# First-round expert gather on the tensor engine: token-block-outer accumulation across two PSUM banks, with reordered waits and filler matmuls

A Trainium2 kernel in raw Bass, reviewed for correctness before it was run.

## The reference

~~~python
import math
import jax
import jax.numpy as jnp
from jax import lax
import numpy as np
D_MODEL = 1024
BATCH = 1
SEQ = 256
DEPTH = 1
DEC_BATCH = 8
DEC_SEQ = 1
PAST_LEN = 256
PAGE_SIZE = 128
N_HEADS = 16
N_KV_HEADS = 8
HEAD_DIM = 64
ATT_WIDTH = N_HEADS * HEAD_DIM
KV_WIDTH = N_KV_HEADS * HEAD_DIM
Q_BLOCK = 128
FORGET_BIAS_INIT = 3.0
SSM_EXPAND = 2
D_INNER = SSM_EXPAND * D_MODEL
SSM_HEAD_DIM = 64
SSM_HEADS = D_INNER // SSM_HEAD_DIM
SSM_GROUPS = 4
D_STATE = 128
CONV_WIDTH = 4
CONV_DIM = D_INNER + 2 * SSM_GROUPS * D_STATE
SSD_CHUNK = 128
N_EXPERTS = 16
N_EXPERT_GROUPS = 4
EXPERTS_PER_GROUP = N_EXPERTS // N_EXPERT_GROUPS
TOP_K = 2
D_FF_EXPERT = D_MODEL // 2
IN_SIZES = (ATT_WIDTH, KV_WIDTH, KV_WIDTH, N_HEADS, D_INNER, CONV_DIM, SSM_HEADS, D_MODEL, D_MODEL)
IN_DIM = ATT_WIDTH + 2 * KV_WIDTH + N_HEADS + D_INNER + CONV_DIM + SSM_HEADS + 2 * D_MODEL
EPS = 1e-6
kernel_name = 'fox_ssd_gated_moe_adaln_decode_step'
def _block(n, size):
    return size if n % size == 0 else n
def split_cols(p, sizes):
    out, o = [], 0
    for s in sizes:
        out.append(p[..., o:o + s])
        o += s
    return out
def rms_norm(x, g):
    xf = x.astype(jnp.float32)
    y = xf * lax.rsqrt(jnp.mean(xf * xf, axis=-1, keepdims=True) + EPS)
    return y.astype(x.dtype) * g
def forgetting_attention(q, cf_q, qpos, k, v, cf_k):
    b, lq = q.shape[0], q.shape[1]
    lk = k.shape[1]
    r = N_HEADS // N_KV_HEADS
    blk = _block(lq, Q_BLOCK)
    nb = lq // blk
    qb = q.reshape(b, nb, blk, N_KV_HEADS, r, HEAD_DIM).transpose(1, 0, 2, 3, 4, 5)
    cqb = cf_q.reshape(b, nb, blk, N_KV_HEADS, r).transpose(1, 0, 3, 4, 2)
    pb = qpos.reshape(nb, blk)
    ck = cf_k.reshape(b, lk, N_KV_HEADS, r).transpose(0, 2, 3, 1)
    kpos = jnp.arange(lk)
    scale = HEAD_DIM ** -0.5
    def one_block(args):
        qi, ci, pi = args
        s = jnp.einsum('bqgrd,bkgd->bgrqk', qi, k).astype(jnp.float32) * scale
        s = s + ci[..., :, None] - ck[..., None, :]
        s = jnp.where(kpos[None, :] <= pi[:, None], s, -jnp.inf)
        p = jax.nn.softmax(s, axis=-1).astype(v.dtype)
        return jnp.einsum('bgrqk,bkgd->bqgrd', p, v)
    o = lax.map(one_block, (qb, cqb, pb))
    return o.transpose(1, 0, 2, 3, 4, 5).reshape(b, lq, ATT_WIDTH)
def ssd_scan(xs, dt, a, bm, cm, s0, chunk):
    b, l, g, r, p = xs.shape
    nc = l // chunk
    ch = lambda t: t.reshape((b, nc, chunk) + t.shape[2:])
    xd = ch(xs * dt[..., None])
    acs = jnp.cumsum(ch(dt * a), axis=2)
    bm, cm = ch(bm), ch(cm)
    tri = jnp.tril(jnp.ones((chunk, chunk), dtype=bool))[:, :, None, None]
    seg = acs[:, :, :, None] - acs[:, :, None, :]
    lmat = jnp.exp(jnp.where(tri, seg, -jnp.inf))
    cb = jnp.einsum('bctgn,bcsgn->bctsg', cm, bm)
    y_diag = jnp.einsum('bctsg,bctsgr,bcsgrp->bctgrp', cb, lmat, xd)
    decay_end = jnp.exp(acs[:, :, -1:] - acs)
    st = jnp.einsum('bcsgn,bcsgr,bcsgrp->cbgrpn', bm, decay_end, xd)
    cdec = jnp.exp(acs[:, :, -1]).transpose(1, 0, 2, 3)
    def step(s, inp):
        st_c, d_c = inp
        return s * d_c[..., None, None] + st_c, s
    s_fin, s_prev = lax.scan(step, s0, (st, cdec))
    y_off = jnp.einsum('bctgn,bctgr,cbgrpn->bctgrp', cm, jnp.exp(acs), s_prev)
    return (y_diag + y_off).reshape(b, l, g, r, p), s_fin
def mamba2_branch(z, xbc, dtr, ssm0, conv0, w):
    b, l = xbc.shape[0], xbc.shape[1]
    r = SSM_HEADS // SSM_GROUPS
    f32 = jnp.float32
    xa = jnp.concatenate([conv0.astype(xbc.dtype), xbc], axis=1)
    conv = w['conv_b'] + sum(xa[:, i:i + l] * w['conv_w'][i] for i in range(CONV_WIDTH))
    conv_new = xa[:, xa.shape[1] - (CONV_WIDTH - 1):]
    u = jax.nn.silu(conv)
    xs, bm, cm = split_cols(u, (D_INNER, SSM_GROUPS * D_STATE, SSM_GROUPS * D_STATE))
    xs = xs.reshape(b, l, SSM_GROUPS, r, SSM_HEAD_DIM).astype(f32)
    bm = bm.reshape(b, l, SSM_GROUPS, D_STATE).astype(f32)
    cm = cm.reshape(b, l, SSM_GROUPS, D_STATE).astype(f32)
    dt = jax.nn.softplus(dtr.astype(f32) + w['dt_bias'].astype(f32)).reshape(b, l, SSM_GROUPS, r)
    a = -jnp.exp(w['a_log'].astype(f32)).reshape(SSM_GROUPS, r)
    s0 = ssm0.astype(f32).reshape(b, SSM_GROUPS, r, SSM_HEAD_DIM, D_STATE)
    y, s_fin = ssd_scan(xs, dt, a, bm, cm, s0, _block(l, SSD_CHUNK))
    y = y + w['d_skip'].astype(f32).reshape(SSM_GROUPS, r)[..., None] * xs
    y = y.reshape(b, l, D_INNER) * jax.nn.silu(z.astype(f32))
    yg = y.reshape(b, l, SSM_GROUPS, D_INNER // SSM_GROUPS)
    yg = yg * lax.rsqrt(jnp.mean(yg * yg, axis=-1, keepdims=True) + EPS)
    y = yg.reshape(b, l, D_INNER).astype(z.dtype) * w['g_ssm']
    s_new = s_fin.reshape(b, SSM_HEADS, SSM_HEAD_DIM, D_STATE).astype(z.dtype)
    return y, s_new, conv_new
def grouped_moe(h, w_router, b_router, w_gate, w_up, w_down):
    shp = h.shape
    t = h.reshape(-1, shp[-1])
    f32 = jnp.float32
    logits = (t @ w_router).astype(f32) + b_router.astype(f32)
    probs = jax.nn.softmax(logits, axis=-1)
    pg = probs.reshape(-1, N_EXPERT_GROUPS, EXPERTS_PER_GROUP)
    gsel = jnp.argmax(jnp.max(pg, axis=-1), axis=-1)
    pin = jnp.take_along_axis(pg, gsel[:, None, None], axis=1)[:, 0]
    vals, idx = lax.top_k(pin, TOP_K)
    wts = vals / jnp.sum(vals, axis=-1, keepdims=True)
    eid = gsel[:, None] * EXPERTS_PER_GROUP + idx
    comb = jnp.sum(jax.nn.one_hot(eid, N_EXPERTS, dtype=f32) * wts[..., None], axis=1)
    act = jax.nn.silu(jnp.einsum('td,edf->tef', t, w_gate)) * jnp.einsum('td,edf->tef', t, w_up)
    act = act * comb.astype(act.dtype)[..., None]
    y = jnp.einsum('tef,efd->td', act, w_down)
    return y.reshape(shp)
def layer(x, c, past, ssm0, conv0, w, w_router, b_router):
    b, l = x.shape[0], x.shape[1]
    mod = jax.nn.silu(c) @ w['w_mod'] + w['b_mod']
    sh1, sc1, gt1, sh2, sc2, gt2 = [m[:, None, :] for m in jnp.split(mod, 6, axis=-1)]
    h = rms_norm(x, w['g_norm1']) * (1 + sc1) + sh1
    proj = h @ w['w_in']
    q, k, v, fl, z, xbc, dtr, ga, gb = split_cols(proj, IN_SIZES)
    q = rms_norm(q.reshape(b, l, N_HEADS, HEAD_DIM), w['g_q'])
    k = rms_norm(k.reshape(b, l, N_KV_HEADS, HEAD_DIM), w['g_k'])
    v = v.reshape(b, l, N_KV_HEADS, HEAD_DIM)
    logf = jax.nn.log_sigmoid(fl.astype(jnp.float32) + w['b_f'].astype(jnp.float32))
    if past is None:
        k_all, v_all, lf_all = k, v, logf
    else:
        k_all = jnp.concatenate([past[0].astype(k.dtype), k], axis=1)
        v_all = jnp.concatenate([past[1].astype(v.dtype), v], axis=1)
        lf_all = jnp.concatenate([past[2].astype(jnp.float32), logf], axis=1)
    cf = jnp.cumsum(lf_all, axis=1)
    qpos = (k_all.shape[1] - l) + jnp.arange(l)
    o_att = forgetting_attention(q, cf[:, cf.shape[1] - l:], qpos, k_all, v_all, cf)
    y_ssm, ssm_new, conv_new = mamba2_branch(z, xbc, dtr, ssm0, conv0, w)
    m = jax.nn.sigmoid(ga) * (o_att @ w['w_pa']) + jax.nn.sigmoid(gb) * (y_ssm @ w['w_pb'])
    x = x + gt1 * (m @ w['w_o'])
    h2 = rms_norm(x, w['g_norm2']) * (1 + sc2) + sh2
    x = x + gt2 * grouped_moe(h2, w_router, b_router, w['w_gate'], w['w_up'], w['w_down'])
    return x, (k, v, logf.astype(x.dtype), ssm_new, conv_new)
def setup_inputs(seed: int = 0) -> dict:
    key = jax.random.key(seed)
    ks = iter(jax.random.split(key, 48))
    f32 = jnp.float32
    n_pages = PAST_LEN // PAGE_SIZE
    n_pool = (DEC_BATCH * n_pages * 5 + 3) // 4
    def nrm(shape, scale):
        return jax.random.normal(next(ks), shape, f32) * scale
    x_prompt = nrm((BATCH, SEQ, D_MODEL), 1.0)
    x_sample = nrm((DEC_BATCH, DEC_SEQ, D_MODEL), 1.0)
    cache_k = nrm((DEPTH, n_pool, PAGE_SIZE, N_KV_HEADS, HEAD_DIM), 1.0)
    cache_v = nrm((DEPTH, n_pool, PAGE_SIZE, N_KV_HEADS, HEAD_DIM), 1.0)
    cache_logf = jax.nn.log_sigmoid(FORGET_BIAS_INIT + nrm((DEPTH, n_pool, PAGE_SIZE, N_HEADS), 1.0))
    state_ssm = nrm((DEPTH, DEC_BATCH, SSM_HEADS, SSM_HEAD_DIM, D_STATE), 0.1)
    state_conv = nrm((DEPTH, DEC_BATCH, CONV_WIDTH - 1, CONV_DIM), 1.0)
    perm = jax.random.permutation(next(ks), n_pool)
    page_table = perm[:DEC_BATCH * n_pages].reshape(DEC_BATCH, n_pages).astype(jnp.int32)
    c_prompt = nrm((BATCH, D_MODEL), 1.0)
    c_sample = nrm((DEC_BATCH, D_MODEL), 1.0)
    w_mod = nrm((DEPTH, D_MODEL, 6 * D_MODEL), 0.5 * D_MODEL ** -0.5)
    b_mod = nrm((DEPTH, 6 * D_MODEL), 0.02)
    g_norm1 = 1.0 + nrm((DEPTH, D_MODEL), 0.05)
    g_norm2 = 1.0 + nrm((DEPTH, D_MODEL), 0.05)
    w_in = nrm((DEPTH, D_MODEL, IN_DIM), D_MODEL ** -0.5)
    b_f = FORGET_BIAS_INIT + nrm((DEPTH, N_HEADS), 0.5)
    g_q = 1.0 + nrm((DEPTH, HEAD_DIM), 0.05)
    g_k = 1.0 + nrm((DEPTH, HEAD_DIM), 0.05)
    conv_w = nrm((DEPTH, CONV_WIDTH, CONV_DIM), CONV_WIDTH ** -0.5)
    conv_b = nrm((DEPTH, CONV_DIM), 0.02)
    dt0 = jnp.exp(jax.random.uniform(next(ks), (DEPTH, SSM_HEADS), f32, math.log(1e-3), math.log(1e-1)))
    dt_bias = dt0 + jnp.log(-jnp.expm1(-dt0))
    a_log = jnp.log(jax.random.uniform(next(ks), (DEPTH, SSM_HEADS), f32, 1.0, 16.0))
    d_skip = 1.0 + nrm((DEPTH, SSM_HEADS), 0.1)
    g_ssm = 1.0 + nrm((DEPTH, D_INNER), 0.05)
    w_pa = nrm((DEPTH, ATT_WIDTH, D_MODEL), ATT_WIDTH ** -0.5)
    w_pb = nrm((DEPTH, D_INNER, D_MODEL), D_INNER ** -0.5)
    w_o = nrm((DEPTH, D_MODEL, D_MODEL), D_MODEL ** -0.5)
    w_router = nrm((D_MODEL, N_EXPERTS), D_MODEL ** -0.5)
    b_router = nrm((N_EXPERTS,), 0.01)
    w_gate = nrm((DEPTH, N_EXPERTS, D_MODEL, D_FF_EXPERT), D_MODEL ** -0.5)
    w_up = nrm((DEPTH, N_EXPERTS, D_MODEL, D_FF_EXPERT), D_MODEL ** -0.5)
    w_down = nrm((DEPTH, N_EXPERTS, D_FF_EXPERT, D_MODEL), D_FF_EXPERT ** -0.5)
    return {'x_prompt': x_prompt, 'x_sample': x_sample, 'cache_k': cache_k, 'cache_v': cache_v,
            'cache_logf': cache_logf, 'state_ssm': state_ssm, 'state_conv': state_conv,
            'page_table': page_table, 'c_prompt': c_prompt, 'c_sample': c_sample,
            'w_mod': w_mod, 'b_mod': b_mod, 'g_norm1': g_norm1, 'g_norm2': g_norm2, 'w_in': w_in,
            'b_f': b_f, 'g_q': g_q, 'g_k': g_k, 'conv_w': conv_w, 'conv_b': conv_b,
            'dt_bias': dt_bias, 'a_log': a_log, 'd_skip': d_skip, 'g_ssm': g_ssm,
            'w_pa': w_pa, 'w_pb': w_pb, 'w_o': w_o, 'w_router': w_router, 'b_router': b_router,
            'w_gate': w_gate, 'w_up': w_up, 'w_down': w_down}
def reference(x_prompt, x_sample, cache_k, cache_v, cache_logf, state_ssm, state_conv, page_table,
              c_prompt, c_sample, w_mod, b_mod, g_norm1, g_norm2, w_in, b_f, g_q, g_k, conv_w, conv_b,
              dt_bias, a_log, d_skip, g_ssm, w_pa, w_pb, w_o, w_router, b_router, w_gate, w_up, w_down):
    bp = x_prompt.shape[0]
    db = x_sample.shape[0]
    yp, ys = x_prompt, x_sample
    kp, vp, lp, sp, cp = [], [], [], [], []
    kq, vq, lq, sq, cq = [], [], [], [], []
    for l in range(DEPTH):
        w = dict(w_mod=w_mod[l], b_mod=b_mod[l], g_norm1=g_norm1[l], g_norm2=g_norm2[l], w_in=w_in[l],
                 b_f=b_f[l], g_q=g_q[l], g_k=g_k[l], conv_w=conv_w[l], conv_b=conv_b[l],
                 dt_bias=dt_bias[l], a_log=a_log[l], d_skip=d_skip[l], g_ssm=g_ssm[l],
                 w_pa=w_pa[l], w_pb=w_pb[l], w_o=w_o[l], w_gate=w_gate[l], w_up=w_up[l], w_down=w_down[l])
        ssm_zero = jnp.zeros((bp, SSM_HEADS, SSM_HEAD_DIM, D_STATE), x_prompt.dtype)
        conv_zero = jnp.zeros((bp, CONV_WIDTH - 1, CONV_DIM), x_prompt.dtype)
        yp, st = layer(yp, c_prompt, None, ssm_zero, conv_zero, w, w_router, b_router)
        kp.append(st[0]); vp.append(st[1]); lp.append(st[2]); sp.append(st[3]); cp.append(st[4])
        past = (cache_k[l][page_table].reshape(db, -1, N_KV_HEADS, HEAD_DIM),
                cache_v[l][page_table].reshape(db, -1, N_KV_HEADS, HEAD_DIM),
                cache_logf[l][page_table].reshape(db, -1, N_HEADS))
        ys, st = layer(ys, c_sample, past, state_ssm[l], state_conv[l], w, w_router, b_router)
        kq.append(st[0]); vq.append(st[1]); lq.append(st[2]); sq.append(st[3]); cq.append(st[4])
    return (yp, ys,
            jnp.stack(kp), jnp.stack(vp), jnp.stack(lp), jnp.stack(sp), jnp.stack(cp),
            jnp.stack(kq), jnp.stack(vq), jnp.stack(lq), jnp.stack(sq), jnp.stack(cq))
_drawn_inputs = setup_inputs
def setup_inputs(seed=0):
    import zlib
    import numpy as np
    out = dict(_drawn_inputs(seed))
    spreads = {}
    factors = {'g_q': 6.185, 'b_router': 4.135}
    for name, (base, spread) in spreads.items():
        noise = np.random.default_rng([zlib.crc32(name.encode()), seed]).standard_normal(out[name].shape)
        drawn = base * np.exp(spread * noise) if base else spread * noise
        out[name] = jnp.asarray(drawn.astype(out[name].dtype))
    for name, factor in factors.items():
        out[name] = (out[name] * factor).astype(out[name].dtype)
    return out
~~~

## The kernel before

This version passed the check below.

Parts that the change does not touch are left out, as marked.

~~~python
import concourse.bass as bass
from concourse import mybir
from contextlib import ExitStack
F32 = mybir.dt.float32
BF16 = mybir.dt.bfloat16
I32 = mybir.dt.int32
ALU = mybir.AluOpType
ACT = mybir.ActivationFunctionType
AX = mybir.AxisListType
D = 1024
NP, NS = 256, 8
T = NP + NS
NC = NS + 1
KD = D // 128
NH, NKV, HD = 16, 8, 64
PAGE, NPG = 128, 2
KVW = NKV * HD
DI, SH, SG, NST = 2048, 32, 4, 128
CD = DI + 2 * SG * NST
NCB = CD // 128
NXB = DI // 128
HB = SH + NH
NE, EPG, NG, FF = 16, 4, 4, 512
EPS = 1e-6
COL_K, COL_V, COL_F = D, D + KVW, D + 2 * KVW
COL_Z = COL_F + NH
COL_X = COL_Z + DI
COL_DT = COL_X + CD
COL_G = COL_DT + SH
IN_DIM = COL_G + 2 * D
TOK = [(0, 128), (128, 128), (256, NS)]
TURN = (0, 2, 4, 6, 1, 3, 5, 7)
SW = 256
SLOT = KD * SW
NSLOT = 6
NBANK = 7
BLK = 64
XW = 3 + NP + 4 * NS
XO = XW - 3
def build(nc, t):
    ctx = ExitStack()
    with ctx:
        def sb(name, shape, dt=F32):
            return ctx.enter_context(nc.sbuf_tensor(name, shape, dt))
        def sem(name):
            return ctx.enter_context(nc.semaphore(name))
# ... lines 47 to 104 left out
        ARENA = 14848
# ... lines 106 to 203 left out
        banks = [ctx.enter_context(nc.psum_tensor(f"bank{i}", [128, 512], F32)) for i in range(8)]
# ... lines 205 to 258 left out
        NOBANK = {"ss", "sm", "ssm", "ys", "sc", "lg", "lgt", "zs"}
# ... lines 260 to 427 left out
        samp_gated = sem("combined_samples_gated")
        samp_read = sem("combined_samples_read")
        samp_added = sem("combined_samples_added")
        dve_step = sem("dve_step")
# ... lines 432 to 448 left out
        def filled(eng, j):
            b, n = bank_of[j]
            eng.wait_ge(bank_filled[b], n)
            return banks[b]
        def release(eng, ins, j):
            b, n = bank_of[j]
# ... lines 455 to 477 left out
        NPAIR = NE // 2
# ... lines 479 to 481 left out
        NMS = len(half) + 1
# ... lines 483 to 497 left out
        def comb_bank(c):
            return banks[(0, 1, 5, 6)[c % 4]]
        block = ctx.enter_context(nc.Block())
        @block.sync
        def _(sp):
# ... lines 503 to 575 left out
            load_half(13)
            filled_by(("hx", 2, 1))
            load_half(17)
            sp.wait_ge(rows_out, 80)
            sp.wait_ge(xf_filled, 3)
            load_half(18)
            load_half(19)
# ... lines 583 to 595 left out
            for j in late:
                a, f, (t0, n) = j[1], j[2], TOK[j[1]]
                read_out(sp, j)
                dst = t["y_prompt"].rearrange("o q d -> (o q) d")[t0:t0 + n] if a < 2 else \
                    t["y_sample"].rearrange("b o d -> (b o) d")
                sp.dma_start(dst[:, 512 * f:512 * f + 512], yout[0:n, a, 512 * f:512 * f + 512]).then_inc(o_y, 16)
# ... lines 602 to 607 left out
        def _(pool):
# ... lines 609 to 672 left out
            pool.wait_ge(bank_filled[bk], use)
            for kind, cache in enumerate((ck, cv)):
                for b in range(NS):
                    if kind == 0 and b == 4:
                        pool.wait_ge(rows_out, 16)
                        score_bias(0)
# ... lines 679 to 739 left out
            def fetch(r, j):
                pool.wait_ge(idx_ready, r * NPAIR + (j + 1))
                pool.wait_ge(xf_filled, (r * NPAIR + j) * 2 + 1)
                pool.sem_inc(rows_may_move, 1)
                pool.indirect_dma_start(xrow, None, h2_d, bass.IndirectOffsetOnAxis(idx[:, j:j + 1], 0),
# ... lines 745 to 754 left out
        def _(act):
# ... lines 756 to 792 left out
            act.wait_ge(consts, 3)
            for a, (t0, n) in enumerate(TOK):
                link(fn(xsq[0:n, :], xin[0:n, a, :], ACT.Square, accum_out=sm2[0:n, a:a + 1]))
            link(fn(sm2[:, 4:6], sm2[:, 0:2], ACT.Sqrt, bias=epsc[:], scale=1.0 / D), sq_ready)
            link(fn(sm2[0:NS, 6:7], sm2[0:NS, 2:3], ACT.Sqrt, bias=epsc[0:NS], scale=1.0 / D), sq_ready)
            for j in jobs:
# ... lines 799 to 803 left out
                ps = filled(act, j) if k in ("mod", "ssq", "q", "k", "qn", "kn", "v", "kt", "vt", "pt", "o2", "xbc",
                                             "sk", "sp", "so", "ct", "bs", "bt", "s1", "fs", "z", "g", "yp", "yn",
                                             "shr", "hx") else None
                if k == "mod":
                    release(act, fn(mrow, ps[:, 0:SW], ACT.Copy), j)
# ... lines 809 to 843 left out
                elif k in ("kt", "vt"):
                    a, (t0, n) = j[1], TOK[j[1]]
                    o, kind = (ktok[a][0:n, 0:KVW], "k") if k == "kt" else (vtok[0:n, a, :], "v")
                    release(act, fn(o, ps[0:n, :], ACT.Copy), j)
                    dst = t[f"{kind}_prompt" if a < 2 else f"{kind}_sample"].rearrange("o b q h d -> (o b q) (h d)")
                    act.dma_start(dst[t0:t0 + n, :] if a < 2 else dst, o).then_inc(o_k if k == "kt" else o_small, 16)
                elif k == "s":
                    p = j[2]
                    act.wait_ge(s_max, 2 * j[1] + p + 1)
                    for q, (lo, hi) in enumerate(((0, 128), (128, 384))):
                        link(fn(pb[:, p, lo:hi], pb[:, p, lo:hi], ACT.Exp, bias=sm2[:, 4 * p + q:4 * p + q + 1],
                                accum_out=sm2[:, 4 * p + 2 + q:4 * p + 3 + q]), s_exp if q else act_step)
# ... lines 856 to 902 left out
                elif k == "ab":
                    a, b = j[1], j[2]
                    if a == 1:
                        filled(act, j)
                        if b >= 3:
                            filled(act, ("y", 1, b - 3))
                        link(fn(ce[:, b % 3, :], banks[bank_of[j][0]][:], ACT.Exp), et_ready)
                    read_out(act, j)
                    link(fn(wd[:, b % 3, :], wd[:, b % 3, :], ACT.Exp), seg_exp)
# ... lines 912 to 929 left out
                elif k == "ssm":
# ... lines 931 to 936 left out
                    for c in range(NXB):
                        if b and c % 8 == 0:
                            act.wait_ge(st_new, 2 * b - 1 + c // 8)
                        ins = fn(bx[:, NST * c:NST * c + NST], bc[:, b, 0, :], ACT.Copy, scale=xdt[:, c, b:b + 1])
# ... lines 941 to 956 left out
                elif k == "o":
                    i = j[1]
                    if i == 0:
                        act.sem_inc(xf_read, 2)
                        act.sem_inc(out_ready, 1)
                        act.sem_inc(samp_read, 1)
                        act.wait_ge(gsc_ready, 1)
                        act.wait_ge(rows_out, 32)
                        act.dma_start(shq, sh_d.rearrange("o (q c) -> (o q) c", c=KD)).then_inc(shq_in, 16)
                    act.wait_ge(x_new, i + 1)
                    fn(hT[:, i, 0:NP], xT[:, i, 0:NP], ACT.Copy, scale=gsc[:, i, NS:NC]).then_inc(xgp_ready, 1)
                    act.wait_ge(xs_new, i + 1)
                    if i >= 4:
                        act.wait_ge(lg_done, (i - 4) // 2 + 1)
                    fn(sqr[:, i % 4, :], xT[:, i, :], ACT.Square).then_inc(sq2_ready, 1)
                elif k == "hx":
                    a, f, (t0, n) = j[1], j[2], TOK[j[1]]
                    act.wait_ge(rstd_ready, 2)
                    rows = h2tok[a].rearrange("s (k p) -> s k p", k=KD)[:, :, 64 * f:64 * f + 64]
                    release(act, fn(rows, ps[0:n, :].rearrange("s (p k) -> s k p", k=KD), ACT.Copy, scale=rstd[0:n, a:a + 1]), j)
                    if f == 1:
                        act.dma_start(h2_d[t0:t0 + n, :], h2tok[a]).then_inc(rows_out, 16)
                elif k == "lgt":
                    act.wait_ge(lg_done, 4)
# ... lines 981 to 989 left out
            def gathered(it, h):
                act.wait_ge(xf_filled, it * 2 + (h + 2))
                for q in range(4):
                    c = 4 * h + q
                    ins = fn(xg[:, c, :], banks[5 + h][:, 128 * q:128 * q + 128], ACT.Identity, bias=shq[:, c:c + 1])
                ins.then_inc(xf_read, 1)
            def put_out(it):
                for q in range(2):
                    act.wait_ge(down_done, it * 2 + (q + 1))
                    act.wait_ge(comb_filled, it * 8 + 1)
                    fn(outs[:, 512 * q:512 * q + 512], banks[2 + q][:], ACT.Copy).then_inc(out_ready, 1)
            def samples_of(it):
                act.wait_ge(samp_added, it + 1)
                for c in range(KD):
                    act.wait_ge(comb_read, it * 8 + (c + 9))
                    fn(ysb[:, c, :], comb_bank(c)[:, NP:T], ACT.Copy).then_inc(samp_read, 1)
            def pair(r, j):
                it = r * NPAIR + j
                act.wait_ge(gate_done, it + 1)
                act.wait_ge(act_ready, it + 1)
                fn(gact, banks[0][:], ACT.Silu).then_inc(silu_ready, 1)
                if j + 1 < NPAIR:
                    for h in range(2):
# ... lines 1013 to 1015 left out
                act.wait_ge(actT_done, it + 1)
                fn(aT.rearrange("p k s -> p (k s)"), banks[4][:], ACT.Copy).then_inc(actT_ready, 1)
                if j:
                    samples_of(r * NPAIR + (j - 1))
# ... lines 1020 to 1025 left out
            def finish():
                for j in late[0::2]:
                    ps, (a, f), n = filled(act, j), j[1:], TOK[j[1]][1]
                    release(act, fn(yout[0:n, a, 512 * f:512 * f + 512], ps[0:n, :], ACT.Copy), j)
            act.wait_ge(shq_in, 16)
# ... lines 1031 to 1042 left out
        def _(dve):
# ... lines 1044 to 1051 left out
            def normed():
                link(gain(8, 48))
                for c in range(KD):
                    v.scalar_tensor_tensor(u[:, c, 0:NP], xT[:, c, 0:NP], gsc[:, c, NS:NC], rs[:, 0, 0:NP],
                                           ALU.mult, ALU.mult).then_inc(hs_ready, 1)
                hs = hT[:, :, NP:T]
                link(v.tensor_tensor(hs, xT[:, :, NP:T], gsc[:, :, 0:NS], ALU.mult))
                link(v.tensor_tensor(hs, hs, rs[:, 0:1, NP:T].to_broadcast([128, KD, NS]), ALU.mult))
            def weigh(a, b):
# ... lines 1061 to 1069 left out
            def select(r, j):
                v.tensor_tensor(sel.rearrange("p a (e s) -> p a e s", e=2),
                                iota[:].unsqueeze(1).unsqueeze(1).to_broadcast([128, 3, 2, BLK]),
                                rk1[:, :, 2 * j:2 * j + 2].unsqueeze(3).to_broadcast([128, 3, 2, BLK]),
# ... lines 1074 to 1085 left out
            for j in jobs:
# ... lines 1087 to 1109 left out
                elif k == "xt":
                    ps, a, f, (t0, n) = filled(dve, j), j[1], j[2], TOK[j[1]]
                    release(dve, v.tensor_copy(xT[:, 4 * f:4 * f + 4, t0:t0 + n],
                                               ps[:, 0:4 * n].rearrange("p (q t) -> p q t", q=4)), j)
                    if a == 2 and f == 1:
                        dve.wait_ge(sq_ready, 2)
                        link(v.reciprocal(sm2[:, 8:10], sm2[:, 4:6]))
                        link(v.reciprocal(sm2[0:NS, 10:11], sm2[0:NS, 6:7]))
                        for b, (t0, n) in enumerate(TOK):
                            v.tensor_scalar(rdiag[0:n, b, 0:n], ident[0:n, 0:n], sm2[0:n, 8 + b:9 + b], None, ALU.mult)\
                             .then_inc(rd_ready, 1)
# ... lines 1121 to 1198 left out
                elif k == "s":
                    ps, p = filled(dve, j), j[2]
                    dve.wait_ge(bias_ready, j[1] + 1)
                    release(dve, v.tensor_tensor(pb[:, p, :], ps[:, 0:384], bias[j[1] % 2][:, p, :], ALU.subtract), j)
                    for q, (lo, hi) in enumerate(((0, 128), (128, 384))):
                        link(v.tensor_reduce(sm2[:, 4 * p + q:4 * p + q + 1], pb[:, p, lo:hi], AX.X, ALU.max, negate=True),
                             s_max if q else dve_step)
                elif k == "sc":
                    p = j[2]
                    dve.wait_ge(s_exp, 2 * j[1] + p + 1)
                    link(v.reciprocal(sm2[:, 4 * p + 2:4 * p + 4], sm2[:, 4 * p + 2:4 * p + 4]))
                    for q, (lo, hi) in enumerate(((0, 128), (128, 384))):
                        link(v.tensor_scalar(pb[:, p, lo:hi], pb[:, p, lo:hi], sm2[:, 4 * p + 2 + q:4 * p + 3 + q], None,
                                             ALU.mult), p_ready if q else dve_step)
                elif k == "xbc":
# ... lines 1214 to 1223 left out
                    for w in range(1, 4):
                        link(v.scalar_tensor_tensor(acc, x[:, w:w + XO], vec[:, 104 + 24 * w + i:105 + 24 * w + i], acc,
                                                    ALU.mult, ALU.add), conv_ready if w == 3 else dve_step)
                elif k == "sk" and j[2] == 1:
                    filled(dve, j)
                    link(v.tensor_copy(ktb(j[1])[:, :, 256], qkT[:, 8:12, NP + TURN[j[1]]]), kcol_ready)
# ... lines 1230 to 1255 left out
                elif k == "ab":
                    ps, a, b = filled(dve, j), j[1], j[2]
                    if b > 2 and b % 2:
                        filled(dve, ("y", a, b - 3))
                    if a == 0 and b == 0:
                        dve.wait_ge(bs_out, 80)
                        for q in range(2):
                            r = slice(64 * q, 64 * q + 64)
                            link(v.tensor_copy(dsk[r, :], dskf[r, q:SH:2]))
                    for i in range(4):
                        h = 4 * b + i
                        if i == 0 and a == 1:
                            dve.wait_ge(et_ready, b + 1)
                        ins = v.tensor_scalar(wd[:, b % 3, 128 * i:128 * i + 128], ps[:, 128 * i:128 * i + 128],
# ... lines 1270 to 1273 left out
                elif k == "y":
                    a, b = j[1], j[2]
                    if b == 4:
                        weigh(a, 7)
                    if a == 1 and b == 2:
                        dve.wait_ge(x2_in, 16 * 5)
                        link(v.tensor_tensor(xdt, x2, dq[:, 0:NS].unsqueeze(1).to_broadcast([128, NXB, NS]), ALU.mult), xds_ready)
# ... lines 1281 to 1347 left out
                elif k == "o":
                    ps, i = filled(dve, j), j[1]
                    v.scalar_tensor_tensor(xT[:, i, 0:NP], ps[:, 0:NP], modT[:, 16 + i, NS:NC], xT[:, i, 0:NP],
                                           ALU.mult, ALU.add).then_inc(x_new, 1)
                    release(dve, v.tensor_tensor(sm2[:, 16:24], ps[:, NP:T], modT[:, 16 + i, 0:NS], ALU.mult), j)
                    link(v.tensor_tensor(xT[:, i, NP:T], xT[:, i, NP:T], sm2[:, 16:24], ALU.add), xs_new)
                    v.tensor_tensor(hT[:, i, NP:T], xT[:, i, NP:T], gsc[:, i, 0:NS], ALU.mult).then_inc(xgs_ready, 1)
                elif k == "sw":
                    ps = filled(dve, j)
# ... lines 1357 to 1362 left out
                elif k == "lgt":
                    dve.wait_ge(sd_ready, 1)
                    link(v.reciprocal(rstd[:, 0:2], rw[0][:, 0:2]), rstd_ready)
                    link(v.reciprocal(rstd[0:NS, 2:3], rw[0][0:NS, 2:3]), rstd_ready)
                    for a, (t0, n) in enumerate(TOK):
                        ins = v.scalar_tensor_tensor(lg[0:n, a, :], logits[0:n, a, 0:NE], rstd[0:n, a:a + 1],
                                                     shw[0:n, a // 2, :], ALU.mult, ALU.add)
# ... lines 1370 to 1400 left out
            def multiply(it):
                dve.wait_ge(silu_ready, it + 1)
                dve.wait_ge(up_done, it + 1)
                v.tensor_tensor(hact.rearrange("s (k p) -> s p k", k=4), gact.rearrange("s (p k) -> s p k", k=4),
                                banks[1][:].rearrange("s (p k) -> s p k", k=4), ALU.mult).then_inc(act_ready, 1)
            def combined(it):
                for c in range(KD):
                    dve.wait_ge(comb_filled, it * 8 + (c + 2))
                    v.scalar_tensor_tensor(xT[:, c, 0:NP], comb_bank(c)[:, 0:NP], modT[:, 40 + c, NS:NC], xT[:, c, 0:NP],
                                           ALU.mult, ALU.add).then_inc(comb_read, 1)
                dve.wait_ge(samp_read, it * 8 + 9)
                v.tensor_tensor(ygs, ysb, modT[:, 40:48, 0:NS], ALU.mult).then_inc(samp_gated, 1)
                dve.wait_ge(samp_gated, it + 1)
                v.tensor_tensor(xT[:, :, NP:T], xT[:, :, NP:T], ygs, ALU.add).then_inc(samp_added, 1)
            def round_of(r, first=False):
                if first:
# ... lines 1417 to 1448 left out
            for j in late[1::2]:
                ps, (a, f), n = filled(dve, j), j[1:], TOK[j[1]][1]
                release(dve, v.tensor_copy(yout[0:n, a, 512 * f:512 * f + 512], ps[0:n, :]), j)
        @block.tensor
        def _(pe):
            mm, tr = nc.tensor.matmul, nc.tensor.transpose
            pe.sem_inc(b7_filled, 1)
            pe.sem_inc(xf_filled, 1)
            pe.sem_inc(comb_filled, 1)
            def start(j):
                b, n = bank_of[j]
                if n > 1:
                    pe.wait_ge(bank_read[b], n - 1)
                return banks[b]
            def done(ins, j):
                ins.then_inc(bank_filled[bank_of[j][0]], 1)
# ... lines 1465 to 1469 left out
            def rows_flipped(j):
                a, f, (t0, n) = j[1], j[2], TOK[j[1]]
                ps = start(j)
                pe.wait_ge(xgp_ready, 4 * f + 4)
                pe.wait_ge(xgs_ready, 4 * f + 4)
                for q in range(4):
                    if a < 2:
                        ins = flip(ps[0:n, 128 * q:128 * q + 128], hT[:, 4 * f + q, t0:t0 + n])
                    else:
                        mm(ps[0:n, 128 * q:128 * q + 128], hT[:, 4 * f + q, t0:t0 + n], ident[:], start=q == 0, stop=False,
                           skip_group_check=True)
                if a < 2:
                    done(ins, j)
            for j in jobs:
                k = j[0]
                ps = start(j) if j in bank_of and k != "hx" and (k != "s" or j[2] == 0) and (k != "ab" or j[2] % 2 == 0) else None
                if k == "cT":
                    pe.wait_ge(consts, 1)
# ... lines 1488 to 1507 left out
                elif k == "xt":
                    a, f, n = j[1], j[2], TOK[j[1]][1]
                    pe.wait_ge(x_in, 48)
                    for q in range(4):
                        c = 4 * f + q
                        ins = flip(ps[:, n * q:n * q + n], xin[0:n, a, 128 * c:128 * c + 128])
                elif k == "ssq":
                    pe.wait_ge(consts, 3)
                    for a, (t0, n) in enumerate(TOK):
                        pe.wait_ge(rd_ready, a + 1)
                        ins = mm(ps[:, t0:t0 + n], onesf[0:n, :], rdiag[0:n, a, 0:n], start=True, stop=True)
                elif k == "cst":
                    pe.wait_ge(st_in, 16)
# ... lines 1521 to 1529 left out
                elif k == "ft":
                    pe.wait_ge(fd_exp, 2)
                    for a, (t0, n) in enumerate(TOK):
                        ins = flip(ps[0:n, HB * a:HB * a + HB], fd[:, t0:t0 + n])
                    for i, x in enumerate((acsT[0:SH, 0:128], acsT[0:SH, 128:256], fdw[0:SH, 1, 0:128],
                                           fdw[0:SH, 1, 128:256], fdw[0:SH, 2, 0:128])):
                        ins = flip(ps[:, 144 + 32 * i:176 + 32 * i], x)
# ... lines 1537 to 1551 left out
                elif k == "kt":
                    t0, n = TOK[j[1]]
                    pe.wait_ge(qk_ready, 1)
                    for m in range(4):
                        ins = flip(ps[0:n, 128 * m:128 * m + 128], qkT[:, 8 + m, t0:t0 + n])
                elif k == "vt":
                    t0, n = TOK[j[1]]
                    read_out(pe, ("v", 3))
                    for m in range(4):
                        ins = flip(ps[0:n, 128 * m:128 * m + 128], vT[:, m, t0:t0 + n])
                elif k == "s":
                    if j[2] == 1:
# ... lines 1564 to 1594 left out
                elif k == "ss":
# ... lines 1596 to 1603 left out
                    for m in range(4):
                        for i in range(b - 3, b + 1):
                            r, o = 32 * (TURN[i] // 2), 32 * (4 * TURN[i] + m)
                            mm(sbank[r:r + 32, 0:257], qbd[:, o:o + 32], ktb(i)[:, m, :], start=b == 3 and m == 0, stop=False,
                               tile_position=(0, r), skip_group_check=True)
                    if b == NS - 1:
                        pe.wait_ge(lf_in, 16 * NS * NPG)
                        pe.wait_ge(lfn_ready, 1)
                        mm(sbank[:, 0:257], lfc[:, 0, :], ntri[:, 128:385], start=False, stop=False, skip_group_check=True)
                        mm(sbank[:, 0:257], lfc[:, 1, :], ntri[:, 0:257], start=False, stop=False, skip_group_check=True)
                        mm(sbank[:, 256:257], lfn[0:NS, :], ntri[0:NS, 384:385], start=False, stop=True, skip_group_check=True)\
                            .then_inc(ss_done, 1)
                    continue
# ... lines 1617 to 1663 left out
                elif k == "ab":
# ... lines 1665 to 1667 left out
                    pair = [ps, start(("ab", a, b + 1))]
                    if a == 0 and b == 0:
                        pe.wait_ge(acs_split, 1)
                        pe.wait_ge(acs_stacked, 32)
# ... lines 1672 to 1722 left out
                elif k == "lg":
# ... lines 1724 to 1726 left out
                    if r == 3:
                        rows_flipped(("hx", 0, 0))
                        for _ in range(5):
                            mm(sbank[:, 416:512], xT[:, 0, 0:128], xT[:, 1, 0:96], start=False, stop=False, skip_group_check=True)
                    pe.wait_ge(xgp_ready, 2 * r + 2)
                    pe.wait_ge(xgs_ready, 2 * r + 2)
                    pe.wait_ge(sq2_ready, 2 * r + 2)
                    for q in range(2):
                        mm(sbank[32 * q:32 * q + 32, 0:T], wr32[:, 2 * r + q, :], hT[:, 2 * r + q, :], start=r == 0,
                           stop=r == 3, tile_position=(0, 32 * q), skip_group_check=True)
                    for q in range(2):
                        ins = mm(sbank[64 + 32 * q:96 + 32 * q, 0:T], onesf[:, 0:32], sqr[:, (2 * r + q) % 4, :], start=r == 0,
                                 stop=r == 3, tile_position=(0, 64 + 32 * q), skip_group_check=True)
                    ins.then_inc(lg_done, 1)
                    continue
                elif k == "lgt":
                    rows_flipped(("hx", 0, 1))
                    pe.wait_ge(lgs_ready, 1)
                    for a, (t0, n) in enumerate(TOK):
                        ins = mm(logits[0:n, a, 0:NE + 1], lgs[:, t0:t0 + n], fold[:], start=True, stop=True)
                    ins.then_inc(lgt_done, 1)
                    continue
                elif k == "hx":
                    if j[1]:
                        rows_flipped(j)
# ... lines 1752 to 1769 left out
                elif k == "pb":
# ... lines 1771 to 1773 left out
                    for c in range(NXB):
                        if i == 0 and c == 0:
                            pe.wait_ge(y_ready, SG + 1)
                        w = slot(("pb", i // 2, c // KD))[:, c % KD, 128 * (i % 2):128 * (i % 2) + 128]
                        ins = mm(ps[:, 0:T], w, yT[:, c, :], start=c == 0, stop=c == NXB - 1)
                elif k == "o":
                    i = j[1]
                    s = slots_of(j)[0]
                    landed(s)
                    for c in range(KD):
                        if i == 0:
                            pe.wait_ge(m_ready, c + 1)
                        ins = mm(ps[:, 0:T], slot(s)[:, c, 128 * (i % 2):128 * (i % 2) + 128], gT[:, c, :],
                                 start=c == 0, stop=c == KD - 1)
                elif k == "rk":
                    pe.wait_ge(sdiag_ready, 1)
                    pe.wait_ge(shdiff_rows, 2)
                    for f in range(2):
                        done(mm(banks[bank_of[("hx", 2, f)][0]][0:NS, :], sdiag, shrow[:, 512 * f:512 * f + 512], start=False,
                                stop=True, skip_group_check=True), ("hx", 2, f))
                    pe.wait_ge(asg_ready, 1)
                    for a in range(4):
                        for b in range(min(a + 1, 3)):
                            n = TOK[b][1]
                            ins = mm(ps[:, NE * a:NE * a + NE], (striu if a == b else onesb)[0:n, :], asb[0:n, b, :],
                                     start=b == 0, stop=b == min(a, 2))
                done(ins, j)
            shifted_at = [bank_of[("hx", 2, f)][0] for f in range(2)]
            assert not {0, 1, 5, 6} & set(shifted_at), shifted_at
            for b in (5, 6):
                pe.wait_ge(bank_read[b], at_moe[b])
            def ids(r, j):
                pe.wait_ge(sel_ready, r * NPAIR + (j + 1))
                pe.wait_ge(b7_read, r * NPAIR + (j + 1))
                for a, (t0, n) in enumerate(TOK):
                    ins = mm(sbank[:, 0:1 + NE], sel[0:n, a, :], tokw[0:n, a, :], start=a == 0, stop=a == 2)
                ins.then_inc(b7_filled, 1)
            def turn(r, j, h):
                it = r * NPAIR + j
                if h == 0:
                    pe.wait_ge(xr_full, it * 16)
                pe.wait_ge(xf_read, it * 2 + (h + 1))
                if j > 2:
                    pe.wait_ge(samp_read, r * (8 * NPAIR) + (8 * (j - 2) + h))
                elif j == 0:
                    pe.wait_ge(samp_read, it * 8 + 1)
                for q in range(4):
                    c = 4 * h + q
                    ins = flip(banks[5 + h][:, 128 * q:128 * q + 128], xrow[:, 128 * c:128 * c + 128])
                ins.then_inc(xf_filled, 1)
            def gather(h):
                pe.wait_ge(sel_ready, 1)
                pe.wait_ge(xf_read, h + 1)
                pe.wait_ge(samp_read, 1)
                for f in range(2):
                    read_out(pe, ("hx", 2, f))
                for q in range(4):
                    c = 4 * h + q
                    for a, (t0, n) in enumerate(TOK):
                        ins = mm(banks[5 + h][:, 128 * q:128 * q + 128], h2tok[a][0:n, 128 * c:128 * c + 128], sel[0:n, a, :],
                                 start=a == 0, stop=a == 2)
                ins.then_inc(xf_filled, 1)
            def weights(r, j, kind, h):
                ws = []
                for e in range(2):
                    m = load_no(j, kind, e, h)
                    s, use = m % NMS, m // NMS + 1
                    if e == 0:
                        pe.wait_ge(moe_full[s // 2], (r * moe_uses(s) + use) * landed_per_use(s))
                    ws.append([rows_of(s, kind, c) for c in range((4, 4, 2)[kind])])
                return ws
            def gate_up(r, j, first=False):
                it = r * NPAIR + j
                for i, sig in enumerate((gate_done, up_done)):
                    if j > 1:
                        pe.wait_ge(samp_read, r * (8 * NPAIR) + (8 * (j - 2) + 6 + i))
                    elif j == 0:
                        pe.wait_ge(samp_read, it * 8 + 1)
                    for h in range(2):
                        if i == 0:
                            pe.wait_ge(xf_read, it * 2 + (3 + h))
                        ws = weights(r, j, i, h)
                        for c in range(4):
                            for e in range(2):
                                ins = mm(banks[i][BLK * e:BLK * e + BLK, :], xg[:, 4 * h + c, BLK * e:BLK * e + BLK],
                                         ws[e][c], start=h == 0 and c == 0, stop=h == 1 and c == 3,
                                         tile_position=(0, BLK * e))
                        ins.then_inc(((gate_half, up_half)[i], sig)[h], 1)
                        if first and i == 0 and h == 0:
                            ids(r, 1)
            def turn_act(it):
                pe.wait_ge(act_ready, it + 2)
                for q in range(4):
                    ins = flip(banks[4][:, 128 * q:128 * q + 128], hact[:, 128 * q:128 * q + 128])
                ins.then_inc(actT_done, 1)
            def down(r, j):
                it = r * NPAIR + j
                pe.wait_ge(actT_ready, it + 1)
                pe.wait_ge(out_ready, it * 2 + 1)
                for h in range(2):
                    ws = weights(r, j, 2, h)
                    for q in range(2):
                        for c in range(2):
                            for e in range(2):
                                ins = mm(banks[2 + q][BLK * e:BLK * e + BLK, :], aT[:, 2 * h + c, BLK * e:BLK * e + BLK],
                                         ws[e][c][:, 512 * q:512 * q + 512], start=h == 0 and c == 0,
                                         stop=h == 1 and c == 1, tile_position=(0, BLK * e))
                        if h == 1:
                            ins.then_inc(down_done, 1)
                        elif q == 1:
                            ins.then_inc(down_half, 1)
            def combine(r, j):
                it = r * NPAIR + j
                pe.wait_ge(selT_ready, it + 1)
                if j + 2 < NPAIR:
                    pe.wait_ge(xf_read, it * 2 + 8)
                for c in range(KD):
                    if c % 4 == 0:
                        pe.wait_ge(out_ready, it * 2 + (c // 4 + 2))
                    if c >= 4:
                        pe.wait_ge(samp_read, it * 8 + (c - 2))
                    mm(comb_bank(c)[:, 0:T], outs[:, 128 * c:128 * c + 128], selT[:, j % 2, :], start=True, stop=True)\
                        .then_inc(comb_filled, 1)
            def round_of(r, first=False):
                if first:
                    gather(0)
                    gather(1)
                    for b in range(5):
                        pe.wait_ge(bank_read[b], at_moe[b])
                    pe.wait_ge(asg_ready, 2)
                    ids(r, 0)
                else:
                    ids(r, 0)
                    turn(r, 0, 0)
                    turn(r, 0, 1)
                    ids(r, 1)
                for j in range(NPAIR):
                    gate_up(r, j, first and j == 0)
                    if j + 1 < NPAIR:
                        turn(r, j + 1, 0)
                        turn(r, j + 1, 1)
                    if j + 2 < NPAIR:
                        ids(r, j + 2)
                    if j:
                        down(r, j - 1)
                    turn_act(r * NPAIR + j)
                    if j:
                        combine(r, j - 1)
            pe.wait_ge(tokrow_ready, 1)
            round_of(0, True)
            pe.wait_ge(rk_ready, 1)
            rounds = pe.value_load(rounds_sb[0:1, 0:1], min_val=1, max_val=5)
            down(0, NPAIR - 1)
            combine(0, NPAIR - 1)
            def finish(n):
                for j in late:
                    a, f, (t0, w) = j[1], j[2], TOK[j[1]]
                    pe.wait_ge(comb_read, n * (8 * NPAIR) + (4 * f + 4))
                    if f == 1:
                        pe.wait_ge(samp_read, n * (8 * NPAIR) + 1)
                    if a == 2:
                        pe.wait_ge(samp_added, n * NPAIR + 1)
                    ps = start(j)
                    for q in range(4):
                        ins = flip(ps[0:w, 128 * q:128 * q + 128], xT[:, 4 * f + q, t0:t0 + w])
                    done(ins, j)
            with pe.If(rounds < 2):
                finish(1)
            with pe.Else():
                with pe.Fori(1, rounds) as r:
                    round_of(r)
                    down(r, NPAIR - 1)
                    combine(r, NPAIR - 1)
                finish(rounds)
OUTS = [("y_prompt", (1, NP, D)), ("y_sample", (NS, 1, D)), ("k_prompt", (1, 1, NP, NKV, HD)),
# ... lines 1949 to 1951 left out
def kernel(**inputs):
# ... lines 1953 to 1957 left out
    for name, x in inputs.items():
        a = np.ascontiguousarray(x)
        arrays["in_" + name] = a
        t[name] = nc.dram_tensor("in_" + name, a.shape, mybir.dt.from_np(a.dtype), kind="ExternalInput").ap()
    for name, shape in OUTS:
        t[name] = nc.dram_tensor("out_" + name, shape, F32, kind="ExternalOutput").ap()
    t["h2_scratch"] = nc.dram_tensor("h2_scratch", (T, D), F32, kind="Internal").ap()
    t["cf_scratch"] = nc.dram_tensor("cf_scratch", (NH, NP), F32, kind="Internal").ap()
    t["sh_scratch"] = nc.dram_tensor("sh_scratch", (1, D), F32, kind="Internal").ap()
    t["bc_scratch"] = nc.dram_tensor("bc_scratch", (SG, NS * 2 * NST), F32, kind="Internal").ap()
    for name in ("sx_scratch", "sy_scratch"):
        t[name] = nc.dram_tensor(name, (DI, NS), F32, kind="Internal").ap()
    t["se_scratch"] = nc.dram_tensor("se_scratch", (SH, 2 * NS + 1), F32, kind="Internal").ap()
# ... lines 1971 to 1974 left out
~~~

## The change

The first MoE round gathers token rows by multiplying `h2tok` blocks with the one-hot `sel`. The new `gather()` handles both halves at once and walks the three token blocks in the outer loop. The two prompt blocks can therefore run before the sample rows have been evacuated, and only the third block waits for `("hx", 2, h)`. Three filler matmuls into bank 5 keep the array busy while `sel` is being made.

~~~diff
--- before.py
+++ after.py
@@ -1820,20 +1820,23 @@
                 for q in range(4):
                     c = 4 * h + q
                     ins = flip(banks[5 + h][:, 128 * q:128 * q + 128], xrow[:, 128 * c:128 * c + 128])
                 ins.then_inc(xf_filled, 1)
-            def gather(h):
+            def gather():
+                pe.wait_ge(xf_read, 2)
+                pe.wait_ge(samp_read, 1)
+                for _ in range(3):
+                    mm(banks[5][:, 0:128], xT[:, 0, 0:128], xT[:, 1, 0:128], start=True, stop=True)
                 pe.wait_ge(sel_ready, 1)
-                pe.wait_ge(xf_read, h + 1)
-                pe.wait_ge(samp_read, 1)
-                for f in range(2):
-                    read_out(pe, ("hx", 2, f))
-                for q in range(4):
-                    c = 4 * h + q
-                    for a, (t0, n) in enumerate(TOK):
-                        ins = mm(banks[5 + h][:, 128 * q:128 * q + 128], h2tok[a][0:n, 128 * c:128 * c + 128], sel[0:n, a, :],
-                                 start=a == 0, stop=a == 2)
-                ins.then_inc(xf_filled, 1)
+                for a, (t0, n) in enumerate(TOK):
+                    for h in range(2):
+                        if a == 2:
+                            read_out(pe, ("hx", 2, h))
+                    for c in range(KD):
+                        ins = mm(banks[5 + c // 4][:, 128 * (c % 4):128 * (c % 4) + 128], h2tok[a][0:n, 128 * c:128 * c + 128],
+                                 sel[0:n, a, :], start=a == 0 and c % 4 == 0, stop=a == 2, skip_group_check=True)
+                        if a == 2 and c % 4 == 3:
+                            ins.then_inc(xf_filled, 1)
             def weights(r, j, kind, h):
                 ws = []
                 for e in range(2):
                     m = load_no(j, kind, e, h)
@@ -1895,10 +1898,9 @@
                     mm(comb_bank(c)[:, 0:T], outs[:, 128 * c:128 * c + 128], selT[:, j % 2, :], start=True, stop=True)\
                         .then_inc(comb_filled, 1)
             def round_of(r, first=False):
                 if first:
-                    gather(0)
-                    gather(1)
+                    gather()
                     for b in range(5):
                         pe.wait_ge(bank_read[b], at_moe[b])
                     pe.wait_ge(asg_ready, 2)
                     ids(r, 0)
~~~

## The check

The check is the build for the chip, then a run in the instruction-level simulator with its race detector on. The run must end, and the outputs must be finite and agree with the reference within bounds. The ways it can end:

A. it passes
B. a data race: two accesses to the same memory (SBUF, PSUM or DRAM) that nothing orders, a PSUM bank conflict among them
C. a semaphore race: a wait that different increments can meet, or an increment or clear that is not ordered with a wait and can change what the wait sees
D. deadlock or hang: instructions wait on each other for ever, whether the build finds the cycle, the simulator stops, or the run times out
E. NaN or inf turns up in an output or on the way
F. wrong values: finite, but they differ from the reference by more than the check allows
G. a read of memory that was never written or still holds another tile's data, or an access out of bounds
H. the build refuses the kernel: no space, an operand or instruction that the hardware rules do not allow, or a check of the builder such as low-precision accumulation
I. the chip stops the program with an error

## The review, before the run

**h2tok, ACT writes against PE reads (least trusted).** ACT fills `h2tok[a]` in its `hx` jobs: `release(act, fn(rows, ps[0:n, :]..., ACT.Copy, scale=rstd...), j)`. The only signal tied to that write is the bank release of `("hx", a, f)`. The old gather waited for `read_out(pe, ("hx", 2, f))`, f = 0 and 1, before its first matmul. ACT runs its `hx` jobs in order with the sample rows last, so those two waits also covered blocks 0 and 1.

The new code waits only under `if a == 2`. The 16 matmuls for a = 0 and a = 1 therefore need some other ordering. Candidates:
- `xf_read >= 2` and `samp_read >= 1` are met by ACT's `sem_inc` calls at job `o`, i == 0, well before any `hx`.
- `sel_ready >= 1` comes from DVE. In the visible code DVE passes `rstd_ready` to ACT and then goes through assignment, `rk` and select. It shows no wait on an ACT `hx` copy.
- In its `rk` branch PE waits for `sdiag_ready`, `shdiff_rows` and `asg_ready`. None is visibly signalled by an `hx` copy of block 1.
- `bank_read[5]` and `bank_read[6]` at `at_moe` cover the jobs in those two banks and earlier work of the engines that released them, not a later `hx` copy in another bank. The assert puts `hx 2,*` inside {2,3,4}. If the seven banks rotate in block-major order, the six `hx` jobs sit at 5,6,0,1,2,3 or at 6,0,1,2,3,4. In the first layout block 0 is covered, but block 1 is in banks 0 and 1. In the second only `hx 0,0` is covered.
- `for b in range(5): pe.wait_ge(bank_read[b], at_moe[b])` would cover them, but it stands after `gather()`.
- `tokrow_ready` has its producer in an omitted part. By its name it concerns token ids.

ACT probably finishes block 1 first in simulated time, since DVE has the longer chain. That is timing and not an order, so a happens-before detector would report an ACT write and a PE read of `h2tok[1]`. An omitted DVE wait on later ACT work would rescue the change.

**PSUM accumulation.** `start` is set only at a == 0 and c % 4 == 0, once per bank. The Trainium skill's PSUM page says such a matmul clears the written bits of the whole bank over the quadrants it writes; here that is all 128 partitions. Columns c % 4 = 1..3 at a == 0 then overwrite, and a = 1, 2 accumulate. The groups use disjoint columns, and `skip_group_check=True` is set. Safe. `rows_flipped` already uses this idiom.

**Filler matmuls.** They write bank 5 after `bank_read[5] >= at_moe[5]`, and the first real matmul restarts that bank. Their `xT` reads follow DVE's `x_new`, then ACT's `xgp_ready`, which PE waited for in `lg`. The next prompt-column write to `xT` is `combined(0)`, gated on `comb_filled` from later PE work. The filler in `lg` already reads the same tiles. Safe.

**Counts.** `xf_filled` starts at 1. The block-2 matmuls at c = 3 and c = 7 bring it to 2 and 3, as before. ACT's `gathered(0, h)` wants `h + 2`, and SP wants 3. Bank 5 is complete at c = 3, and ACT may read it while PE writes bank 6. Safe.

**Deadlock.** ACT's sample `hx` jobs need PE's `rk`, which precedes the gather. The moved waits form no cycle.

**Shapes and numerics.** Each product is [n,128]ᵀ × [n,128] into [128,128], with the same operands and the same block order per column. Bank and column indices match `gathered`. `sel` is complete at `sel_ready`. No new dtype appears.

Chances: A 0.38, B 0.54, C 0.02, D 0.01, E 0.01, F 0.01, G 0.02, H 0.01, I 0.00.
Forecast: B.

## The result

The version failed with a data race.

~~~text
RaceCondition: Single-core race (core 0)
READ(conv_out) without proper synchronization with prior op WRITE(conv_out) which is Activation instruction #551, but this READ is only synchronized with Activation instructions through #549.
Prior Instruction I-2954 : ACT Activation wait:S[row_rstd_ready]>=2 out=[dt.float32@conv_out_set+1024:[[6336, 128], [128, 8], [1, 64]]] in=[dt.float32@bank0_set:[[512, 128], [1, 8], [8, 64]], 0, dt.float32@conv_tails_set+501:[[648, 128], [1, 1]], 0] func=ActivationFunctionType.Copy  update:S[bank_read0]++1
Current Instruction I-8706 :  PE Matmult out=[dt.float32@bank5_set:[[512, 128], [1, 128]]] in=[dt.float32@conv_states_set+128:[[576, 128], [1, 128]], dt.float32@conv_out_set+1024:[[6336, 128], [1, 128]]] start_tensor_calc=False stop_tensor_calc=False tile_size=(128, 128) tile_position=(0, 0) 
~~~

## The repair

A later version passed the same check. Against the failing version:

~~~diff
--- before.py
+++ after.py
@@ -1823,20 +1823,19 @@
                 ins.then_inc(xf_filled, 1)
             def gather():
                 pe.wait_ge(xf_read, 2)
                 pe.wait_ge(samp_read, 1)
                 for _ in range(3):
                     mm(banks[5][:, 0:128], xT[:, 0, 0:128], xT[:, 1, 0:128], start=True, stop=True)
                 pe.wait_ge(sel_ready, 1)
                 for a, (t0, n) in enumerate(TOK):
                     for h in range(2):
-                        if a == 2:
-                            read_out(pe, ("hx", 2, h))
+                        read_out(pe, ("hx", a, h))
                     for c in range(KD):
                         ins = mm(banks[5 + c // 4][:, 128 * (c % 4):128 * (c % 4) + 128], h2tok[a][0:n, 128 * c:128 * c + 128],
                                  sel[0:n, a, :], start=a == 0 and c % 4 == 0, stop=a == 2, skip_group_check=True)
                         if a == 2 and c % 4 == 3:
                             ins.then_inc(xf_filled, 1)
             def weights(r, j, kind, h):
                 ws = []
                 for e in range(2):
                     m = load_no(j, kind, e, h)
~~~

## Why

The fault is the guard in the new `gather()`:

`if a == 2:`
`read_out(pe, ("hx", 2, h))`

Before the change, both `hx 2` waits stood in front of every gather matmul. ACT writes `h2tok` in its `hx` jobs, and the sample rows come after the prompt rows in the job list; the list is left out, but the pass of the earlier version, which shows no other wait for block 1, fits this order. A wait for the sample copies therefore covered the earlier copies of blocks 0 and 1 as well. The change put the token block in the outer loop and moved the wait to the third block. The reads for a = 0 and a = 1 lost that cover, and nothing replaced it for a = 1.

The tool's message identifies the pair.
- **Reader.** The output is the first 128 columns of `bank5`, so c = 0. `start_tensor_calc=False` rules out a = 0 at this c, since `start=a == 0 and c % 4 == 0`. `stop_tensor_calc=False` rules out a = 2. The read is thus the first matmul of block a = 1, and its second input starts at `conv_out_set+1024`. The first input's `+128` agrees with `sel[0:n, 1, :]`, if `sel` begins at offset 0.
- **Writer.** An ACT copy waits on `row_rstd_ready` >= 2, writes 8 runs of 64 with step 128 over 128 partitions from the same `+1024`, reads `bank0_set` and ends with `S[bank_read0]++1`. That is the `hx` copy of block 1 with f = 0. With f = 1 the runs would start 64 elements after the block's base.

The signal attached to this write is the increment of `bank_read0`. Of the `at_moe` waits, those that stand before the gather are `for b in (5, 6): pe.wait_ge(bank_read[b], at_moe[b])`. The wait that includes bank 0, `for b in range(5):`, comes after `gather()` in code order. `xf_read` and `samp_read` reach their values at ACT's first `o` job. `sel_ready` carried no later ACT order either, since the tool found PE synchronized with ACT only through #549, and the write is #551.

It fits that #549 is the copy of block 0, f = 1, and #550 is the `act.dma_start(h2_d[t0:t0 + n, :], h2tok[a])` after it. The message does not show this numbering.

**The repair.** One line does it: `read_out(pe, ("hx", a, h))` without the guard. For a = 1, PE now waits for both halves of block 1 before it reads them. The increment is attached to the ACT copy itself, so the wait is for the completed write. This is a real ordering edge and does not merely silence the check. The repaired version passed.

For a = 2 the wait is unchanged. For a = 0 the new wait is probably redundant: no race was reported on block 0, and the banks 5 and 6 waits would cover it if its copies use those banks. `bank_of` and `at_moe` are left out, so the printed lines alone do not show that. A repair with waits for a = 1 and a = 2 only was not run.

The filler matmuls, the single `start` per bank, `skip_group_check=True` and the `xf_filled` counts have nothing to do with the fault. They stand unchanged in the passing version.

## On a chip

The ordering is really missing, and the Trainium skill's architecture overview says engines run in parallel and synchronize only through semaphores, so a chip could let PE load old `conv_out` bytes in place of block 1 and gather wrong rows with no error. Whether PE would ever get there before ACT on a chip is not shown; the `sel` chain on DVE may usually make it late.

## The review in hindsight

The review forecast B and named the right pair: ACT's `hx` write of `h2tok[1]` against PE's gather read. The deciding step was asking what the old wait had covered beyond its name: "those two waits also covered blocks 0 and 1". It then went through each remaining wait as a possible replacement and noticed that the `range(5)` bank waits come after `gather()`.

Its first bank layout, with block 1 in banks 0 and 1, agrees with the tool where the tool speaks: the writer reads `bank0_set` and increments `bank_read0`. The second layout is ruled out by that.

The review left a way to A open: "An omitted DVE wait on later ACT work would rescue the change". The message shows there was none that PE inherited through `sel_ready`. The printed lines could not close that point. The places it called safe, namely the accumulation flags, the filler matmuls and the counts, are the same in the version that passed.

## What to carry to other kernels

When a wait is moved later or put under a condition, list every access it used to stand in front of, including earlier writes it covered only because the producing engine works in order. Each access now ahead of the wait needs an ordering, direct or through a chain of waits, after the instruction it conflicts with. A wait on a third engine supplies it only if that engine's signal is itself ordered after that instruction, so check the chain; a set of bank waits that comes after the read does not supply it.
